# A change to a kernel

A Trainium2 kernel in raw Bass. Each change is traced through the code before it is run; then its result is given, and at the end why.

## The inputs

From the reference program:

~~~python
D_MODEL = 1024
BATCH = 1
SEQ = 512
DEPTH = 2
MEM_LEN = 256
MIX_WIDTH = D_MODEL
A_WIDTH = MIX_WIDTH // 2
HGRN_HEAD_DIM = 128
HGRN_HEADS = A_WIDTH // HGRN_HEAD_DIM
HGRN_CHUNK = 64
B_WIDTH = MIX_WIDTH - A_WIDTH
CONV_WIDTH = 31
C_WIDTH = MIX_WIDTH // 2
MOBA_HEAD_DIM = 64
MOBA_HEADS = C_WIDTH // MOBA_HEAD_DIM
MOBA_BLOCK = 256
MOBA_TOPK = 3
MOBA_QCHUNK = 64
D_WIDTH = MIX_WIDTH - C_WIDTH
SGU_CHUNK = 128
SGU_GROUPS = 4
SGU_GROUP_DIM = D_WIDTH // SGU_GROUPS
XA_HEADS = 4
XA_HEAD_DIM = D_MODEL // XA_HEADS
FFN_HIDDEN = ((-(-8 * D_MODEL // 3) + 255) // 256) * 256
EVEN_IN = 4 * A_WIDTH + 2 * B_WIDTH
ODD_IN = 3 * C_WIDTH + 2 * D_WIDTH
N_EVEN = (DEPTH + 1) // 2
N_ODD = DEPTH // 2
EPS = 1e-6
_first_inputs = first_inputs
_narrow_inputs = first_inputs
DEPTH_2 = 1
DIFF_HEADS = 4
DIFF_HEAD_DIM = 64
DIFF_QK = DIFF_HEADS * 2 * DIFF_HEAD_DIM
DIFF_V = DIFF_HEADS * 2 * DIFF_HEAD_DIM
RWKV_HEAD_DIM = 64
RWKV_WIDTH = D_MODEL // 2
DECAY_RANK = 64
def setup_inputs(seed=0):
    out = dict(first_inputs(seed))
    for name, value in second_inputs(seed + 1).items():
        if name != "x":
            out[name + "_2"] = value
    for name, value in third_inputs(seed + 2).items():
        if name != "x":
            out[name + "_3"] = value
    return out
def setup_inputs(seed=0):
    import zlib
    import numpy as np
    out = dict(_drawn_inputs(seed))
    spreads = {}
    factors = {}
    for name, (base, spread) in spreads.items():
        noise = np.random.default_rng([zlib.crc32(name.encode()), seed]).standard_normal(out[name].shape)
        drawn = base * np.exp(spread * noise) if base else spread * noise
        out[name] = jnp.asarray(drawn.astype(out[name].dtype))
    for name, factor in factors.items():
        out[name] = (out[name] * factor).astype(out[name].dtype)
    return out
~~~

## The kernel

This version passes the check below. Parts that the changes do not touch are left out, as marked.

~~~python
import math
from contextlib import ExitStack
import numpy as np
import concourse.bass as bass
from concourse import mybir
F32 = mybir.dt.float32
F32R = mybir.dt.float32r
U32 = mybir.dt.uint32
ALU = mybir.AluOpType
ACT = mybir.ActivationFunctionType
AX = mybir.AxisListType
P = 128
S = 512
TT = S // P
D = 1024
KT = D // P
MEM = 256
# ... lines 18 to 99 left out
class Steps:
    def __init__(self, eng, sem, names, sems):
        self.eng, self.sem, self.names, self.sems, self.n, self.seen = eng, sem, names, sems, 0, 0
    def do(self, ins, name=None):
        ins.then_inc(self.sem, 1)
        self.n = self.n + 1
        if name is not None:
            self.names[name] = (self.sem, self.n)
    def settle(self):
        if self.seen is not self.n:
            self.eng.wait_ge(self.sem, self.n)
            self.seen = self.n
    def wait(self, *names):
        for name in names:
            sem, n = self.names[name] if name in self.names else self.names["unknown"]
            self.eng.wait_ge(self.sems.get(sem.name, sem), n)
def program(nc, io, names):
    ctx = ExitStack()
    with ctx:
        def sb(name, shape, dt=F32):
            return ctx.enter_context(nc.sbuf_tensor(name, shape, dt))
        sems = {}
        def sem(name):
            sems[name] = ctx.enter_context(nc.semaphore(name))
            return sems[name]
        X = sb("X", [P, KT, S])
# ... lines 126 to 129 left out
        A = sb("A", [P, 38, S])
        VEC = sb("VEC", [P, NVEC])
        CST = sb("CST", [P, NCONST])
        SD = sb("SD", [P, S])
        SM = sb("SM", [P, 160])
        PS = ctx.enter_context(nc.psum_tensor("PS", [P, 8, S], F32))
        TAB = nc.dram_tensor("bias_by_distance", [4, 384], F32, kind="Internal").ap()
        raw_full = [sem(f"raw_full{i}") for i in range(RAW)]
# ... lines 138 to 143 stand in the diff
        MH = YH[:, 0:4, :].rearrange("p a (b c) -> p (a b) c", c=MEM)
        ML = YL[:, 0:4, :].rearrange("p a (b c) -> p (a b) c", c=MEM)
        def vec(name, k=0, n=1):
            return VEC[:, VCOL[name] + k:VCOL[name] + k + n]
        def cst(name, rows=P, k=0, n=None):
            n = dict(CONSTS)[name] if n is None else n
            return CST[0:rows, CCOL[name] + k:CCOL[name] + k + n]
        ident, ones, ones64 = cst("ident"), cst("ones"), cst("ones64")
        def T(i, n=None):
            return A[:, i, :] if n is None else A[:, i:i + n, :]
        def W2(i, n):
            return A[:, i:i + n, :].rearrange("p a b -> p (a b)")
        def bank(b, cols=S, rows=P, base=0):
            return PS[base:base + rows, b, 0:cols]
        mm = nc.tensor.matmul
        evac = [0]
        def unit_passes(out, hi, lo, xh, xl, first, last):
            mm(out, hi, xh, start=first, stop=False)
            mm(out, hi, xl, start=False, stop=False)
            return mm(out, lo, xh, start=False, stop=last)
        def pe_tile(pe, u, e, slot, b, xh, xl, cols):
            pe.wait_ge(split_done, u + 1)
            pe.wait_ge(banks_free, e + 1)
            for k in range(KT):
                last = unit_passes(bank(b, cols), WH[:, slot, k * P:(k + 1) * P], WL[:, slot, k * P:(k + 1) * P],
                                   xh[:, k, 0:cols], xl[:, k, 0:cols], k == 0, k == KT - 1)
            last.then_inc(unit_done, 1)
        def pe_start(pe, st, ready, u, e, xs, cols=S):
            pe.wait_ge(split_done, u + 2)
            pe.wait_ge(banks_free, e + 2)
            for k in range(KT):
                st.wait(f"{ready}.lo{k}")
                for j, (xh, xl) in enumerate(xs):
                    c = slice(k * P, (k + 1) * P)
                    last = unit_passes(bank((e + j) % 4, cols), WH[:, (u + j) % SPLIT, c], WL[:, (u + j) % SPLIT, c],
                                       xh[:, k, 0:cols], xl[:, k, 0:cols], k == 0, k == KT - 1)
                    if k == KT - 1:
                        last.then_inc(unit_done, 1)
        def pe_linear(pe, st, ready, u0, e0, xh, xl, cols, n):
            xh, xl = (XH, XL) if xh is None else (xh, xl)
            first = 0
            if ready is not None:
                pe_start(pe, st, ready, u0, e0, [(xh, xl), (xh, xl)], cols)
                for j in range(2, 4):
                    pe_tile(pe, u0 + j, e0 + j, (u0 + j) % SPLIT, (e0 + j) % 4, xh, xl, cols)
                first = 1
            if n // 4 > first:
                with pe.Fori(first, n // 4) as i:
                    for j in range(4):
                        pe_tile(pe, u0 + i * 4 + j, e0 + i * 4 + j, (u0 + j) % SPLIT, (e0 + j) % 4, xh, xl, cols)
            for j in range(n // 4 * 4, n):
                pe_tile(pe, u0 + j, e0 + j, (u0 + j) % SPLIT, (e0 + j) % 4, xh, xl, cols)
        def each_tile(eng, st, n, e0, u0, take, steps=0):
# ... lines 197 to 212 left out
        class Linear:
            def __init__(self, name, dst=None, func=ACT.Copy, xh=None, xl=None, cols=S, n=None, ready=None, add=None,
                         scale=1.0, alpha=None, pre=(), squares=None, total=False, u_off=0):
# ... lines 216 to 236 left out
            def vector(self, dve, st):
# ... lines 238 to 241 left out
                for j in range(KT + 1):
                    if j < KT:
                        dve.wait_ge(unit_done, U0[self.name] + j + 1)
                        x, b = X[:, j, :], bank((self.e0 + j) % 4)
                        if self.alpha is None:
                            ins = nc.vector.tensor_tensor(x, x, b, ALU.add)
                        else:
                            ins = nc.vector.scalar_tensor_tensor(out=x, in0=x, scalar=self.alpha, in1=b, op0=ALU.mult, op1=ALU.add)
                        ins.then_inc(banks_free, 1)
                    if j >= 2 and (self.squares is not None or self.total):
                        term = lambda q: T(self.squares + q) if self.squares is not None else X[:, q, :]
                        if self.squares is not None:
                            st.wait(f"{self.name}.sq{j - 1}")
# ... lines 255 to 258 left out
        class Pairs:
# ... lines 260 to 265 left out
            def tensor(self, pe, st):
# ... lines 267 to 271 left out
                first = 0 if self.ready is None else 1
# ... lines 273 to 293 left out
            def vector(self, dve, st):
# ... lines 295 to 298 left out
                with dve.Fori(0, self.n // 2) as i:
                    for j in range(2):
# ... lines 301 to 306 left out
                        else:
                            nc.vector.tensor_tensor(SG[:, j, :], SG[:, j, :], other, ALU.mult).then_inc(pair_products, 1)
# ... lines 309 to 311 left out
        SG = sb("SG", [P, 4, S])
        pair_products = sem("pair_products")
        class TokenMajor:
# ... lines 315 to 338 left out
            def scalar(self, act, st):
# ... lines 340 to 342 left out
                for h in range(self.halves):
                    e = self.e0 + h * self.tiles
                    act.wait_ge(unit_done, self.u0 + 4 * h + 4)
                    for t in range(self.tiles):
                        nc.scalar.activation(self.dst(self.h0 + h, t), bank((e + t) % 4), ACT.Copy).then_inc(banks_free, 1)
            def vector(self, dve, st):
                pass
        class Down:
# ... lines 351 to 369 left out
            def scalar(self, act, st):
                act.wait_ge(banks_free, 4 + self.e0)
                for k in range(NH):
# ... lines 373 to 375 left out
                    st.do(nc.scalar.activation(YH[:, self.hslot(k), :], T(k), ACT.Copy), f"{self.name}.hi{k}")
            def vector(self, dve, st):
# ... lines 378 to 382 left out
                for j in range(KT):
# ... lines 384 to 387 left out
                    if self.alpha is None:
                        nc.vector.tensor_tensor(X[:, j, :], X[:, j, :], bank(j), ALU.add).then_inc(banks_free, 1)
                    else:
                        nc.vector.scalar_tensor_tensor(out=X[:, j, :], in0=X[:, j, :], scalar=self.alpha, in1=bank(j),
                                                       op0=ALU.mult, op1=ALU.add).then_inc(banks_free, 1)
        class Stage:
            def __init__(self, **fns):
                self.fns = fns
                self.e = evac[0]
                PLAN.append(self)
            def run(self, role, eng, st):
# ... lines 399 to 404 stand in the diff
                return xc(i) if center else groups[g][k]
            def tensor(pe, st, e):
                if not stream:
                    pe.wait_ge(banks_free, 4 + e)
# ... lines 409 to 417 stand in the diff
                        if g >= 2:
                            st.wait(f"{id}.xc{sum(len(x) for x in groups[:g - 1]) - 1}")
                        for k, t in enumerate(tiles):
                            if stream:
                                pe.wait_ge(banks_free, e - KT + 5 + k)
                            if arrive is not None:
                                st.wait(arrive(k))
                            last = mm(bank(b0 + g % 2, cols), sums, t, start=(k == 0), stop=(k == len(tiles) - 1))
                        st.do(last, f"{id}.mean{g}")
                    if g >= 1 or not center:
# ... lines 428 to 441 stand in the diff
                st.wait(*[id + ".in"] * (id + ".in" in names))
                i = 0
                for g, tiles in enumerate(groups):
                    for k in range(len(tiles)):
                        if squared or (summed is not None and not center):
                            continue
                        if stream:
                            act.wait_ge(banks_free, e - KT + 5 + k)
                        if arrive is not None:
                            st.wait(arrive(k))
                        if center:
# ... lines 453 to 464 stand in the diff
                if center:
                    for g, tiles in enumerate(groups):
                        st.wait(f"{id}.mean{g}")
                        for k, t in enumerate(tiles):
# ... lines 469 to 481 stand in the diff
        NR = sb("NR", [P, 2, S])
        def split(id, tiles, hi, lo, ready=None):
            def scalar(act, st, e):
                for k, t in enumerate(tiles):
                    if ready is not None:
                        st.wait(ready(k))
                    st.do(nc.scalar.activation(hi[:, k, :], t, ACT.Copy), f"{id}.hi{k}")
            def vector(dve, st, e):
# ... lines 490 to 495 left out
        def split_hi_tiles(id, tiles, hi, ready, bias=None):
            def scalar(act, st, e):
                for k, t in enumerate(tiles):
                    st.wait(ready(k))
                    if bias is not None:
                        st.do(nc.scalar.activation(t, t, ACT.Identity, bias=vec(bias, k)), f"{id}.biased{k}")
                        st.settle()
                    st.do(nc.scalar.activation(hi[:, k, :], t, ACT.Copy), f"{id}.hi{k}")
# ... lines 504 to 507 left out
        def rmsnorm(id, gain, src=None, hi=None, lo=None, cols=S, s0=0, summed=None, stream=False, arrive=None, squared=False):
            src = [X[:, k, :] for k in range(KT)] if src is None else src
            hi, lo = (XH, XL) if hi is None else (hi, lo)
            if cols == S:
                sq = lambda i: T(s0 + i)
            else:
                v = A[:, s0:s0 + 4, :].rearrange("p a (b c) -> p (a b) c", c=cols)
                sq = lambda i: v[:, i, :]
            def apply(st, g, k, x, rstd):
                st.do(nc.vector.scalar_tensor_tensor(out=sq(k), in0=x, scalar=vec(gain, k), in1=rstd,
                                                     op0=ALU.mult, op1=ALU.mult), f"{id}.y{k}")
                if k >= 1:
                    split_lo_tile(st, id, k - 1, sq(k - 1), hi, lo)
                if k == KT - 1:
                    split_lo_tile(st, id, k, sq(k), hi, lo)
            colnorm(id, [src], D, "eps6", False, apply, sq, None, cols=cols, summed=summed, stream=stream,
                    arrive=arrive, squared=squared, b0=-2 if stream else 4)
            split_hi_tiles(id, [sq(k) for k in range(KT)], hi, ready=lambda k: f"{id}.y{k}")
        def layernorm(id, gain, bias, split_it=True, summed=None, stream=False, arrive=None):
            def apply(st, g, k, x, rstd):
                st.do(nc.vector.scalar_tensor_tensor(out=X[:, k, :], in0=x, scalar=vec(gain, k), in1=rstd,
                                                     op0=ALU.mult, op1=ALU.mult), f"{id}.y{k}")
                if split_it and k >= 2:
                    split_lo_tile(st, id, k - 2, X[:, k - 2, :], XH, XL)
                if split_it and k == KT - 1:
                    split_lo_tile(st, id, k - 1, X[:, k - 1, :], XH, XL)
                    split_lo_tile(st, id, k, X[:, k, :], XH, XL)
            tiles = [X[:, k, :] for k in range(KT)]
            colnorm(id, [tiles], D, "eps5", True, apply, lambda i: T(i), lambda i: T(8 + i), summed=summed, stream=stream,
                    arrive=arrive, b0=0 if stream else 4)
            if split_it:
                split_hi_tiles(id, tiles, XH, ready=lambda k: f"{id}.y{k}", bias=bias)
            else:
                def scalar(act, st, e):
                    for k, t in enumerate(tiles):
                        st.wait(f"{id}.y{k}")
                        st.do(nc.scalar.activation(t, t, ACT.Identity, bias=vec(bias, k)), f"{id}.biased{k}")
                Stage(scalar=scalar)
        class Attention:
            def __init__(self, id, heads, keys, score, value, outd, dst, comps=1, scale=1.0, ptile=0, nkeys=4, lam=None, nsub=1, prob=None, pt=None):
                self.id, self.heads, self.keys, self.score, self.value, self.outd, self.dst = id, heads, keys, score, value, outd, dst
                self.comps, self.scale, self.nkeys, self.lam, self.nsub = comps, scale, nkeys, lam, nsub
                self.ptiles = (lambda n: A[:, ptile + n, :]) if prob is None else prob
                pt0 = ptile + 8 if pt is None else pt
                self.pts = [A[:, pt0:pt0 + 4, :], SG]
# ... lines 553 to 556 left out
            def tensor(self, pe, st):
                pe.wait_ge(banks_free, 4 + self.e)
                st.wait(*[self.id + ".in"] * (self.id + ".in" in names))
                n = self.heads * self.comps
                for m in range(n + 1):
                    if m < n:
                        for i in range(TT):
# ... lines 564 to 567 left out
                    if m >= 1 and m % self.comps == 0:
                        h = m // self.comps - 1
                        for i in range(TT):
# ... lines 571 to 575 left out
                            for j in range(self.keys(i)):
                                last = nc.tensor.transpose(PS[:, 4 + i % 2, j * P:(j + 1) * P],
                                                           self.ptiles(4 * (self.comps * (h % 2)) + i)[:, j * P:(j + 1) * P], ident)
# ... lines 579 to 581 left out
                self.outputs(st, self.heads - 1)
            def outputs(self, st, h):
                for i in range(TT):
                    st.wait(f"{self.id}.pt{h}.{i}")
                for s in range(self.nsub):
# ... lines 587 to 590 left out
                    base, rows = self.outd(h)
                    for j in range(self.nkeys):
                        c0 = j * P if self.nkeys == TT and self.keys(0) == 1 else 0
                        last = mm(PS[base:base + rows, ob, c0:S], self.value(h, j, s), self.pts[h % 2][:, j, c0:S],
                                  start=(j == 0), stop=(j == self.nkeys - 1))
                    st.do(last, f"{self.id}.pv{h}.{s}")
            def scalar(self, act, st):
                st.settle()
                n = self.heads * self.comps
                for m in range(n + 1):
                    if m < n:
                        for i in range(TT):
# ... lines 603 to 605 left out
                            st.do(nc.scalar.activation(self.prob(m, i), bank(i, self.keys(i) * P), ACT.Exp,
                                                       bias=SM[:, (m % 2) * 4 + i:(m % 2) * 4 + i + 1], scale=self.scale,
# ... lines 608 to 618 left out
            def vector(self, dve, st):
                st.settle()
                n = self.heads * self.comps
                for m in range(n + 1):
                    if m < n:
                        for i in range(TT):
                            st.wait(f"{self.id}.sc{m}.{i}")
                            mx = SM[:, (m % 2) * 4 + i:(m % 2) * 4 + i + 1]
                            st.settle()
                            st.do(nc.vector.tensor_reduce(mx, bank(i, self.keys(i) * P), AX.X, ALU.max, negate=True))
                            if self.scale != 1.0:
                                st.settle()
                                st.do(nc.vector.tensor_scalar(mx, mx, self.scale, None, ALU.mult))
                            names[f"{self.id}.max{m}.{i}"] = (vector_steps, st.n)
                        for i in range(TT):
                            st.wait(f"{self.id}.exp{m}.{i}")
                            c, h = m % self.comps, m // self.comps
                            s = SM[:, 8 + (m % 2) * 4 + i:9 + (m % 2) * 4 + i]
                            r = SM[:, 16 + (m % 2) * 4 + i:17 + (m % 2) * 4 + i]
                            st.settle()
                            st.do(nc.vector.reciprocal(r, s))
# ... lines 640 to 653 left out
                self.take(st, self.heads - 1)
                names[f"{self.id}.done"] = (vector_steps, st.n)
            def take(self, st, h):
                for s in range(self.nsub):
                    st.wait(f"{self.id}.pv{h}.{s}")
                    base, rows = self.outd(h)
                    ob = 6 + (h * self.nsub + s) % 2
                    st.do(nc.vector.tensor_copy(self.dst(h, s), PS[base:base + rows, ob, :]), f"{self.id}.o{h}.{s}")
        def at(i):
            return lambda j: A[:, bass.ds(i + j, 1), :]
        def mark(name, engine="vector"):
            def f(eng, st, e):
                names[name] = (st.sem, st.n)
# ... lines 667 to 672 left out
        def dma(id, dst, src, ready=(), settle=True):
            k = nload[0]
            nload[0] += 1
            def f(act, st, e):
                act.wait_ge(banks_free, 4 + e)
                st.wait(*ready)
                act.dma_start(dst, src).then_inc(loads[k], 16)
                names[id] = (loads[k], 16)
# ... lines 681 to 688 stand in the diff
            rmsnorm(f"xn{l}", f"norm_xattn{l}", summed=("l0.out.sum", "l1.out.sum")[l])
            def early(act, st, e):
                act.wait_ge(banks_free, 4 + e)
                st.wait(f"x{l}.clear")
                if l == 0:
                    st.do(a_.activation(A[:, 20:22, :], SG[:, 0:2, :], ACT.Copy))
                for t in range(2):
                    st.do(a_.activation(T(24 + 2 * t), SG[:, 2 + t, :], ACT.Copy), f"x{l}.early")
            Stage(scalar=early)
            k0 = 4 if l == 0 else 0
            Linear(f"x{l}.k", dst=lambda j: KM[:, bass.ds(j + k0, 1), :], xh=MH, xl=ML, cols=MEM)
# ... lines 700 to 705 left out
            Attention(f"xa{l}", 4, lambda i: 2, score, lambda h, j, s: W2(24 + 2 * j, 2)[:, h * 256 + s * P:h * 256 + (s + 1) * P],
                      lambda h: (0, P), lambda h, s: T(28 + 2 * h + s), scale=1.0 / 16, nkeys=2, nsub=2)
            split(f"xo{l}", [T(28 + k) for k in range(KT)], XH, XL, ready=lambda k: f"xa{l}.o{k // 2}.{k % 2}")
            Linear(f"x{l}.o", add=True, ready=f"xo{l}", squares=0)
        def early_values(l):
            TokenMajor(f"x{l}.va", 1, lambda h, t: SG[:, 2 + t, :], MH, ML, tiles=2)
# ... lines 712 to 714 left out
        dma("reset0", T(36), io["reset"])
        memt = A[:, 28:32, :].rearrange("p a (b c) -> p (a b) c", c=MEM)
        rmsnorm("n0", "norm_mix0")
        LB = 24
        def lower_bounds(st):
            r = [vec("lb", 4 * i, 4) for i in range(3)]
            m = SM[:, LB + 12:LB + 16]
# ... lines 722 to 725 left out
            for i in range(3):
                st.do(v.tensor_tensor(SM[:, LB + 4 * i:LB + 4 * i + 4], r[i], m, ALU.subtract), "lb.centred")
        vs(lower_bounds)
        def lb_exp(act, st, e):
            st.wait("lb.centred")
            st.do(a_.activation(SM[:, LB:LB + 12], SM[:, LB:LB + 12], ACT.Exp), "lb.exp")
        Stage(scalar=lb_exp)
        def lb_ratio(st):
            st.wait("lb.exp")
            m = SM[:, LB + 12:LB + 16]
            st.do(v.tensor_tensor(m, SM[:, LB:LB + 4], SM[:, LB + 4:LB + 8], ALU.add))
            st.settle()
            st.do(v.tensor_tensor(m, m, SM[:, LB + 8:LB + 12], ALU.add))
            st.settle()
            st.do(v.reciprocal(m, m))
            st.settle()
            st.do(v.tensor_tensor(SM[:, LB:LB + 4], SM[:, LB:LB + 4], m, ALU.mult))
            st.settle()
            st.do(v.tensor_scalar(SM[:, LB + 4:LB + 8], SM[:, LB:LB + 4], -1.0, 1.0, ALU.mult, ALU.add))
        vs(lb_ratio)
        def mem_squares(act, st, e):
            act.wait_ge(mem_loaded, 16)
            sq = A[:, 32:36, :].rearrange("p a (b c) -> p (a b) c", c=MEM)
            for k in range(KT):
                st.do(a_.activation(sq[:, k, :], memt[:, k, :], ACT.Square), f"mem.sq{k}")
# ... lines 751 to 754 left out
        def depthwise(st, src, dst, taps, w, b, n, k0=0, first=None, last=0):
# ... lines 756 to 820 left out
        def h_turn_pe(pe, st, e):
            pe.wait_ge(banks_free, 4 + e)
            st.wait("h.scaled")
            for n in range(8):
                h, src = n // 2, (16, 0)[n % 2]
# ... lines 826 to 870 left out
        def h_vec(dve, st, e):
            for h in range(4):
# ... lines 873 to 883 left out
                for c in range(1, 7):
                    st.settle()
                    st.do(v.scalar_tensor_tensor(out=S2[:, (c + 1) * P:(c + 2) * P], in0=S2[:, c * P:(c + 1) * P],
                                                 scalar=SM[:, DEC + 8 * h + c:DEC + 8 * h + c + 1], in1=kv(c),
                                                 op0=ALU.mult, op1=ALU.add))
                names[f"h.state{h}"] = (vector_steps, st.n)
        def h_act(act, st, e):
            for h in range(4):
                st.wait(f"h.o{h}")
                st.do(a_.activation(T(16 + h), bank(6 + h % 2), ACT.Copy), f"h.out{h}")
        Stage(tensor=h_pe, vector=h_vec, scalar=h_act)
        mark("ho.in", "scalar")
        def h_apply(st, g, k, x, rstd):
            st.do(v.scalar_tensor_tensor(out=x, in0=x, scalar=vec("hgrn_out_norm", g), in1=rstd, op0=ALU.mult, op1=ALU.mult))
# ... lines 898 to 901 left out
        def c_apply(st, g, k, x, rstd):
            st.do(v.scalar_tensor_tensor(out=x, in0=x, scalar=vec("conv_ln_g", k), in1=rstd, op0=ALU.mult, op1=ALU.mult), f"cl.y{k}")
        colnorm("cl", [[T(4 + k) for k in range(4)]], 512, "eps6", True, c_apply, lambda i: T(24 + i), lambda i: T(8 + i), b0=0)
        def c_silu(act, st, e):
            for k in range(4):
                st.wait(f"cl.y{k}")
                st.do(a_.activation(T(8 + k), T(8 + k), ACT.Silu, bias=vec("conv_ln_b", k)), f"y0.{4 + k}")
# ... lines 909 to 915 left out
        rmsnorm("n1", "norm_mix1", s0=24, stream=True)
        dma("sgu_w", T(36), io["sguw"])
        dma("sgu_b", T(37)[0:1, :], io["sgub"])
# ... lines 919 to 921 left out
        def causal_score(q0, k0):
            def score(h, c, i, out):
                b = 64 * (h % 2)
                mm(out, A[b:b + 64, q0 + h // 2, i * P:(i + 1) * P], A[b:b + 64, k0 + h // 2, 0:(i + 1) * P], start=True, stop=False)
                return mm(out[:, i * P:(i + 1) * P], ident, cst("cadd"), start=False, stop=True)
            return score
        Attention("moba", 8, lambda i: i + 1, causal_score(12, 16), lambda h, j, s: T(20 + j)[:, h * 64:(h + 1) * 64],
                  lambda h: (64 * (h % 2), 64), lambda h, s: A[64 * (h % 2):64 * (h % 2) + 64, 32 + h // 2, :], scale=0.125)
        def z_apply(st, g, k, x, rstd):
            st.do(v.scalar_tensor_tensor(out=x, in0=x, scalar=vec("sgu_ln_g", g), in1=rstd, op0=ALU.mult, op1=ALU.mult))
            st.settle()
            st.do(v.tensor_scalar(x, x, vec("sgu_ln_b", g), None, ALU.add), f"z.{g}")
        colnorm("zn", [[T(28 + g)] for g in range(4)], P, "eps6", True, z_apply, lambda i: T(16 + i), lambda i: T(12 + i), b0=0)
        def sgu_mask(st):
            st.wait("sgu_w")
            for g in range(4):
                st.do(v.tensor_tensor(T(36)[:, g * P:(g + 1) * P], T(36)[:, g * P:(g + 1) * P], cst("causalT"), ALU.mult), "sgu.w")
        vs(sgu_mask)
        def sgu_pe(pe, st, e):
            for g in range(4):
                st.wait(f"z.{g}")
# ... lines 943 to 949 stand in the diff
                st.wait(f"z.copied{g}")
# ... lines 951 to 968 stand in the diff
              ready=lambda k: "moba.done" if k < 4 else f"z.mixed{k - 4}")
        mark("x1.clear", "vector")
        Linear("l1.out", add=True, ready="y1", squares=0)
        xattn(1)
        rmsnorm("fn1", "norm_ffn1", summed="x1.o.sum")
        ffn(1)
        def to_residual(id, gain):
            def apply(st, g, k, x, rstd):
                st.do(v.scalar_tensor_tensor(out=X[:, k, :], in0=x, scalar=vec(gain, k), in1=rstd, op0=ALU.mult, op1=ALU.mult), f"{id}.x{k}")
            return apply
        allx = [X[:, k, :] for k in range(KT)]
        colnorm("end1", [allx], D, "eps6", False, to_residual("end1", "final_norm"), lambda i: T(24 + i), None, stream=True, b0=-2)
        layernorm("li", "ln_in_g", "ln_in_b", arrive=lambda k: f"end1.x{k}")
        dma("spill", io["spill"], X[:], ready=["li.lo7"])
        dma("onehot", T(30)[0:32, 0:384], io["onehot"], ready=["li.lo7"])
        dma("rel", T(31)[0:32, 0:4], io["rel"])
        dma("lamv", T(29)[:, 0:256], io["lam"])
        Linear("s.q", dst=at(12), ready="li", pre=["li.lo7"], scale=0.125)
# ... lines 987 to 992 left out
        def t5_act(act, st, e):
            st.wait("t5.g")
            st.do(a_.activation(T(28)[0:4, 0:384], PS[0:4, 0, 0:384], ACT.Copy), "t5.row")
        Stage(tensor=t5_pe, scalar=t5_act)
        dma("t5.out", TAB, T(28)[0:4, 0:384], ready=["t5.row"])
        BT = W2(36, 2).rearrange("p (h c) -> p h c", h=4)
        dma("t5.in", BT, bass.AP(tensor=TAB.tensor, offset=0, ap=[[1, P], [384, 4], [1, 256]]), ready=["t5.out"])
        def t5_mask(st):
            st.wait("t5.in")
            for h in range(4):
                st.do(v.tensor_tensor(BT[:, h, P:2 * P], BT[:, h, P:2 * P], cst("caddR"), ALU.add), "t5.masked")
        LAM = 40
        def lam_dots(st):
# ... lines 1006 to 1009 left out
            st.do(v.tensor_reduce(SM[:, LAM:LAM + 2], T(29)[:, 256:384].rearrange("p (a b) -> p a b", b=64), AX.X, ALU.add), "lam.dots")
        vs(lam_dots)
        def lam_exp(act, st, e):
            st.wait("lam.dots")
            st.do(a_.activation(SM[:, LAM:LAM + 2], SM[:, LAM:LAM + 2], ACT.Exp), "lam.exp")
        Stage(scalar=lam_exp)
        def lam_diff(st):
            st.wait("lam.exp")
            st.do(v.tensor_tensor(SM[:, LAM + 2:LAM + 3], SM[:, LAM:LAM + 1], SM[:, LAM + 1:LAM + 2], ALU.subtract))
            st.settle()
            st.do(v.tensor_scalar(SM[:, LAM + 2:LAM + 3], SM[:, LAM + 2:LAM + 3], LAMBDA0, None, ALU.add))
            st.do(v.tensor_scalar(SM[:, LAM + 3:LAM + 4], vec("subln_g"), 1.0 - LAMBDA0, None, ALU.mult))
# ... lines 1022 to 1024 left out
        def diff_score(h, c, i, out):
            b = 64 * c
            mm(out, A[b:b + 64, 12 + h, i * P:(i + 1) * P], A[b:b + 64, 16 + h, 0:(i + 1) * P], start=True, stop=False)
            if i >= 2:
                mm(out[:, 0:(i - 1) * P], bcast(ident[0:32, 31:32], P), bcast(T(31)[0:32, h:h + 1], (i - 1) * P), start=False, stop=False)
# ... lines 1030 to 1110 left out
        def rw_lora_act(act, st, e):
            st.wait("rw.p12")
            st.do(a_.activation(A[0:64, 12, :], A[0:64, 12, :], ACT.Tanh), "rw.tanh")
            st.wait("rw.p13")
            st.do(a_.activation(T(13), T(13), ACT.Sigmoid))
            upa_act(act, st, 0)
            st.wait("rw.p3")
            for j in range(4):
                st.wait(f"rw.zmm{j}")
                st.do(a_.activation(T(14 + j), bank(j), ACT.Sigmoid, bias=vec("w0", j)), f"rw.w{j}")
            st.wait("rw.p7")
            for j in range(4):
                st.wait(f"rw.amm{j}")
                st.do(a_.activation(T(18 + j), bank(4 + j), ACT.Sigmoid, bias=vec("a0", j)), f"rw.a{j}")
            st.wait("rw.kk3")
# ... lines 1126 to 1129 left out
            st.wait("rw.kmax")
            st.do(a_.activation(W2(22, 4), W2(22, 4), ACT.Sqrt), "rw.knorm")
        def rw_lora_pe(pe, st, e):
            round_pe(pe, st, 0)
            pe.wait_ge(banks_free, up_frees(0))
            st.wait("lora", "rw.tanh")
# ... lines 1136 to 1140 left out
            st.wait("rw.w3")
            round_pe(pe, st, 1)
            st.wait("rw.a3")
            round_pe(pe, st, 2)
            pe.wait_ge(banks_free, up_frees(2))
            for j in range(4):
                st.wait(f"rw.sq{j}")
                st.do(mm(bank(j), ones64, T(22 + j), start=True, stop=True), f"rw.ksum{j}")
            pe.wait_ge(banks_free, up_frees(3))
            for j in range(4):
                st.wait(f"rw.rk{j}")
                st.do(mm(bank(4 + j), ones64, T(34 + j), start=True, stop=True), f"rw.rksum{j}")
            st.wait("rw.kmax")
            round_pe(pe, st, 3)
            st.wait("rk.v")
# ... lines 1156 to 1159 left out
        def rw_keys(dve, st, e):
            st.wait("rw.w3", "reset1")
# ... lines 1162 to 1167 left out
            st.wait("rw.a3", "rw.amm3")
# ... lines 1169 to 1176 left out
            for j in range(4):
                st.wait(f"rw.ksum{j}")
                st.do(v.tensor_scalar(T(22 + j), bank(j), 1e-24, None, ALU.max), "rw.kmax")
            for j in range(4):
                st.wait(f"rw.rksum{j}")
                st.do(v.tensor_tensor(T(34 + j), T(8 + j), bank(4 + j), ALU.mult), "rk.v")
            st.wait("rw.knorm")
# ... lines 1184 to 1207 left out
        def p1_dve(dve, st, e):
            def exponents(j):
                E = EX[j % 2]
                if j == 1:
                    st.wait("rk.out")
# ... lines 1213 to 1280 left out
        def scores_pe(st, t, g):
            i = f"r{t}.{g}"
            G2 = GS[g][2]
            heads = heads_of(g)
# ... lines 1285 to 1309 left out
        def scores_dve(st, t, g):
# ... lines 1311 to 1315 left out
            if t == 0:
                st.wait("ma.out1", "gb.out", "rk.out")
# ... lines 1318 to 1327 left out
        def solve_pe(st, t, g, step):
            i, B = f"r{t}.{g}", 4 * g
            heads = heads_of(g)
# ... lines 1331 to 1336 left out
            def apply(L, name):
                for n in range(4):
                    last = mm(PS[:, B + 2 + n // 2, (n % 2) * 256:(n % 2 + 1) * 256], blk(L, n), rhs(n, 0, 256), start=True, stop=True)
                st.do(last, i + name)
# ... lines 1341 to 1415 left out
        def state_pe(st, t):
            for cc in range(2):
                n, r = 2 * t + cc, 64 * cc
                rows = slice(r, r + 64)
# ... lines 1420 to 1427 left out
                for h in range(8):
# ... lines 1429 to 1431 left out
                    mm(o, T(4 + j)[rows, c], T(8 + j)[rows, c], start=True, stop=False)
                    if h == 0:
                        st.wait(f"u{n}")
                    last = mm(o, T(18 + j)[rows, c], UT[rows, slot(h), :], start=False, stop=True)
# ... lines 1436 to 1445 left out
        def state_dve(st, t):
            for cc in range(2):
                n, r = 2 * t + cc, 64 * cc
                rows = slice(r, r + 64)
                st.wait(f"u.mm{n}")
                st.settle()
                st.do(v.tensor_tensor(UT[rows].rearrange("p (w j) c -> p w j c", w=2), RHS[rows, :, 64:P].rearrange("p (w j) c -> p w j c", w=2),
                                      PS[rows, 5:7, 0:256].rearrange("p w (j c) -> p w j c", j=4), ALU.add), f"u{n}")
                if n == 0:
                    st.do(v.memset(SD[:], 0.0))
                st.settle()
                d = SM[:, DCY:DCY + 32].rearrange("p (j c) -> p j c", j=4)[:, :, n:n + 1].to_broadcast([P, 4, 64])
# ... lines 1458 to 1463 left out
        def rw_pe(pe, st, e):
            for t in range(TT):
                scores_pe(st, t, 0)
                scores_pe(st, t, 1)
                st.wait(f"r{t}.1.rhs")
                for step in range(STEPS):
                    for g in range(2):
                        solve_pe(st, t, g, step)
                state_pe(st, t)
        def rw_act(act, st, e):
            for t in range(TT):
                scores_act(st, t, 0)
                scores_act(st, t, 1)
# ... lines 1477 to 1482 stand in the diff
            for t in range(TT):
                scores_dve(st, t, 0)
                scores_dve(st, t, 1)
                for step in range(STEPS):
                    for g in range(2):
                        solve_dve(st, t, g, step)
# ... lines 1489 to 1503 stand in the diff
            st.do(v.scalar_tensor_tensor(out=x, in0=x, scalar=vec("lnx_g", g), in1=rstd, op0=ALU.mult, op1=ALU.mult))
            st.settle()
            st.do(v.scalar_tensor_tensor(out=x, in0=x, scalar=vec("lnx_b", g), in1=T(34 + g), op0=ALU.add, op1=ALU.add))
            st.settle()
            st.do(v.tensor_tensor(x, x, bank(g), ALU.mult), f"yb.{g}")
        colnorm("gn", [[T(26 + j)] for j in range(4)], 64, "epsx", True, gn_apply, lambda i: T(i), lambda i: T(18 + i), sums=ones64)
# ... lines 1510 to 1516 stand in the diff
                if r == 7:
                    pe.wait_ge(banks_free, up_frees(5))
                ups_pe(pe, st, r)
        def upb_act(act, st, e):
            gates_act(act, st, 7, lambda n: SG[:, n, :])
        def upb_dve(dve, st, e):
            st.wait("ma.in", "gb.in0", "gb.in1")
            for r in range(4, 8):
                ups_dve(dve, st, r, (lambda n: SG[:, n, :]) if r == 7 else (lambda n: T(GB[r - 4][n])), lambda q: T(4 + q))
        Stage(tensor=upb_pe, scalar=upb_act, vector=upb_dve)
        evac[0] += 16
        dma("unspill", X[:], io["spill"], ready=["yb.ready"])
# ... lines 1529 to 1534 left out
        layernorm("end2", "ln2_g", "ln2_b", split_it=False, stream=True)
        rmsnorm("tn", "norm_g3", s0=24, arrive=lambda k: f"end2.biased{k}")
        dma("spill3", io["spill3"], X[:], ready=["end2.biased7"])
# ... lines 1538 to 1540 left out
        def gif_act(act, st, e):
# ... lines 1542 to 1544 left out
            st.do(a_.activation(IG[0:4, :], PS[0:4, b, :], ACT.Identity, bias=vec("ml_bi")[0:4, :]))
            st.do(a_.activation(FL[0:4, :], PS[32:36, b, :], ACT.Copy))
            st.do(a_.activation(FX[0:8, :], PS[64:72, b, :], ACT.Copy))
            st.settle()
            st.do(a_.activation(FL[0:4, :], FL[0:4, :], ACT.Identity, bias=vec("ml_bf")[0:4, :]), "gif.f")
            st.do(a_.activation(FX[0:8, :], FX[0:8, :], ACT.Identity, bias=vec("fox_bf")[0:8, :]), "gif.x")
            st.settle()
            for t, n, r in ((35, 4, FL), (36, 8, FX)):
# ... lines 1553 to 1555 left out
                st.do(a_.activation(x, x, ACT.Exp, scale=-1.0))
                st.settle()
                st.do(a_.activation(x, x, ACT.Ln, bias=cst("one")[0:n, :]), f"gif.ln{n}")
# ... lines 1559 to 1596 left out
        def ml_cols_pe(pe, st, e):
            pe.wait_ge(banks_free, 4 + e)
            st.wait("ml.rows", "ml.qk")
# ... lines 1600 to 1602 left out
        def ml_cols_act(act, st, e):
            st.wait("ml.cols")
# ... lines 1605 to 1699 left out
        def pool_windows(st):
            for g in range(4):
                src = [T(2 * g), T(2 * g + 1)]
                for lv in range(g + 1):
# ... lines 1704 to 1709 left out
                    src = dst
# ... lines 1711 to 1740 left out
        def pool_act(act, st, e):
            st.wait("pd.ready")
            act.wait_ge(unit_done, U0["t.pool"] + 2)
            for k in range(KT):
                a_.activation(T(8 + k), bank(k), ACT.Copy, scale=vec("pool_scale", k)).then_inc(banks_free, 1)
# ... lines 1746 to 1777 left out
        def _(sp):
            xin = io["xT"].rearrange("(k p) t -> p k t", p=P)
            sp.dma_start(X[:], xin).then_inc(params, 16)
            sp.dma_start(CST[:], io["consts"]).then_inc(params, 16)
            sp.dma_start(VEC[:], io["vecs"]).then_inc(params, 16)
# ... lines 1783 to 1786 left out
            sp.dma_start(memv, io["memT"].rearrange("(k p) t -> p k t", p=P)).then_inc(mem_loaded, 16)
# ... lines 1788 to 1795 left out
        def _(pool):
            def unit(u, fill, j, guard):
# ... lines 1798 to 1800 left out
                nc.gpsimd.tensor_tensor(WH[:, j % SPLIT, :], RW[:, j, :], cst("one").to_broadcast([P, D]), ALU.mult).then_inc(split_hi, 1)
# ... lines 1802 to 1894 left out
def laid_out(inputs):
    i = {k: np.asarray(a) for k, a in inputs.items()}
    lora = np.zeros((P, D), np.float32)
# ... lines 1898 to 1905 left out
def declare(nc, arrays):
    io = {n: nc.dram_tensor(f"in_{n}", a.shape, mybir.dt.from_np(a.dtype), kind="ExternalInput").ap() for n, a in arrays.items()}
    io["outT"] = nc.dram_tensor("out_T", (D, S), F32, kind="ExternalOutput").ap()
    for n in ("spill", "spill3"):
        io[n] = nc.dram_tensor(n, (P, KT, S), F32, kind="Internal").ap()
    io["spill_gates"] = nc.dram_tensor("spill_gates", (P, 6, S), F32, kind="Internal").ap()
    io["spill_rk"] = nc.dram_tensor("spill_rk", (P, 4, S), F32, kind="Internal").ap()
    return io
def kernel(**inputs):
# ... lines 1915 to 1918 left out
    for counting in (True, False):
        nc = _bacc.Bacc("TRN2", target_bir_lowering=False, num_devices=1, dynamic_dma_scratch_size=1024)
        io = declare(nc, arrays)
        names["unknown"] = (nc.alloc_semaphore("unknown"), 1)
# ... lines 1923 to 1927 left out
~~~

## The check

Each version is built for the chip and then run in the instruction-level simulator with its race detector on. The run must end, and the outputs must be finite and agree with the reference within bounds. A version can fail by a data race, a semaphore race, a deadlock, NaN or inf, wrong values, a read of memory that it has not written, or a refusal by the build. The simulator fills memory that was never written with NaN and refuses most reads of bytes that still belong to an earlier tile.

## Change 1, to the kernel above

~~~diff
--- before.py
+++ after.py
@@ -138,6 +138,7 @@
         split_hi, split_done = sem("split_hi"), sem("split_done")
         unit_done = sem("unit_done")
         banks_free = sem("banks_free")
+        g2_loaded, rk_loaded = sem("g2_loaded"), sem("rk_loaded")
         params, mem_loaded = sem("params"), sem("mem_loaded")
         loads = [sem(f"load{i}") for i in range(24)]
         scalar_steps, vector_steps, tensor_steps = sem("scalar_steps"), sem("vector_steps"), sem("tensor_steps")
@@ -399,6 +400,8 @@
                 if role in self.fns:
                     st.settle()
                     self.fns[role](eng, st, self.e)
+        def bcast(ap, n):
+            return ap.to_broadcast([ap.shape[0], n])
         def colnorm(id, groups, n, eps, center, apply, sq, xc, sums=ones, cols=S, b0=4, summed=None, stream=False, arrive=None, squared=False):
             def src(g, k):
                 i = sum(len(x) for x in groups[:g]) + k
@@ -409,9 +412,12 @@
                 st.wait(*[id + ".in"] * (id + ".in" in names))
                 if summed is not None:
                     st.wait(summed)
-                    st.do(mm(bank(b0 if center else b0 + 2), sums, SD[:], start=True, stop=True), f"{id}.mean0" if center else f"{id}.var0")
                     if center:
+                        st.do(mm(bank(b0), sums, SD[:], start=True, stop=True), f"{id}.mean0")
                         squares(pe, st, 0)
+                    else:
+                        st.do(token_sums(0, SD[:], True, True), f"{id}.var0")
+                    spread(st)
                     return
                 for g, tiles in enumerate(groups):
                     if center:
@@ -428,14 +434,35 @@
                         squares(pe, st, g - 1 if center else g)
                 if center:
                     squares(pe, st, len(groups) - 1)
+                spread(st)
+            heads = 1 if sums is ones else 2
+            tiles_t = cols // P
+            ncol = len(groups) * tiles_t * heads
+            RS = SM[:, 104:104 + ncol]
+            def token_sums(g, x, first, last):
+                for t in range(tiles_t):
+                    c = (g * tiles_t + t) * heads
+                    ins = mm(PS[:, b0 + 2, c:c + heads], x[:, t * P:(t + 1) * P], sums[:, 0:P:P // heads],
+                             start=(first and g == 0 and t == 0), stop=(last and g == len(groups) - 1 and t == tiles_t - 1))
+                return ins
             def squares(pe, st, g):
                 i0 = sum(len(x) for x in groups[:g])
-                if g >= 2:
-                    st.wait(f"{id}.std{g - 2}")
                 for k in range(len(groups[g])):
                     st.wait(f"{id}.sq{i0 + k}")
-                    last = mm(bank(b0 + 2 + g % 2, cols), sums, sq(i0 + k), start=(k == 0), stop=(k == len(groups[g]) - 1))
+                    last = token_sums(g, sq(i0 + k), k == 0, k == len(groups[g]) - 1)
                 st.do(last, f"{id}.var{g}")
+            def spread(st):
+                st.wait(f"{id}.inv")
+                for g in range(len(groups)):
+                    if g >= 2:
+                        st.wait(f"{id}.rstd{g - 2}")
+                    for t in range(tiles_t):
+                        for q in range(heads):
+                            c = (g * tiles_t + t) * heads + q
+                            rows = P // heads
+                            last = mm(PS[q * rows:(q + 1) * rows, 4 + g % 2, t * P:(t + 1) * P], bcast(RS[:, c:c + 1], rows), ident,
+                                      start=True, stop=True)
+                    st.do(last, f"{id}.rep{g}")
             def scalar(act, st, e):
                 if not stream:
                     act.wait_ge(banks_free, 4 + e)
@@ -453,12 +480,8 @@
                             st.wait(f"{id}.xc{i}")
                         st.do(nc.scalar.activation(sq(i), src(g, k), ACT.Square), f"{id}.sq{i}")
                         i += 1
-                for g in range(len(groups)):
-                    st.wait(f"{id}.var{g}")
-                    if g >= 2:
-                        st.wait(f"{id}.rstd{g - 2}")
-                    st.do(nc.scalar.activation(NR[:, g % 2, 0:cols], bank(b0 + 2 + g % 2, cols), ACT.Sqrt,
-                                               bias=cst(eps), scale=1.0 / n), f"{id}.std{g}")
+                st.wait(f"{id}.var{len(groups) - 1}")
+                st.do(nc.scalar.activation(RS, PS[:, b0 + 2, 0:ncol], ACT.Sqrt, bias=cst(eps), scale=1.0 / n), f"{id}.std")
             def vector(dve, st, e):
                 dve.wait_ge(banks_free, 4 + e)
                 i = 0
@@ -469,13 +492,12 @@
                             st.do(nc.vector.scalar_tensor_tensor(out=xc(i), in0=bank(b0 + g % 2, cols), scalar=-1.0 / n,
                                                                  in1=t, op0=ALU.mult, op1=ALU.add), f"{id}.xc{i}")
                             i += 1
+                st.wait(f"{id}.std")
+                st.do(nc.vector.reciprocal(RS, RS), f"{id}.inv")
                 for g, tiles in enumerate(groups):
-                    st.wait(f"{id}.std{g}")
-                    st.settle()
-                    st.do(nc.vector.reciprocal(NR[:, g % 2, 0:cols], NR[:, g % 2, 0:cols]))
-                    st.settle()
+                    st.wait(f"{id}.rep{g}")
                     for k in range(len(tiles)):
-                        apply(st, g, k, src(g, k), NR[:, g % 2, 0:cols])
+                        apply(st, g, k, src(g, k), bank(4 + g % 2, cols))
                     st.settle()
                     names[f"{id}.rstd{g}"] = (vector_steps, st.n)
             Stage(tensor=tensor, scalar=scalar, vector=vector)
@@ -681,8 +703,6 @@
             Stage(scalar=f)
         def vs(f):
             Stage(vector=lambda dve, st, e: (dve.wait_ge(banks_free, 4 + e), f(st)))
-        def bcast(ap, n):
-            return ap.to_broadcast([ap.shape[0], n])
         v, a_ = nc.vector, nc.scalar
         def xattn(l):
             KM = A[:, 20:24, :].rearrange("p a (b c) -> p (a b) c", c=MEM)
@@ -943,7 +963,7 @@
                 if g >= 2:
                     st.wait(f"z.copied{g - 2}")
                 for t in range(TT):
-                    last = nc.tensor.transpose(PS[:, 4 + g % 2, t * P:(t + 1) * P], T(12 + g)[:, t * P:(t + 1) * P], ident)
+                    last = nc.tensor.transpose(PS[:, 6 + g % 2, t * P:(t + 1) * P], T(12 + g)[:, t * P:(t + 1) * P], ident)
                 st.do(last, f"z.turned{g}")
             st.wait("sgu.w", "sgu_b")
             for g in range(4):
@@ -951,18 +971,18 @@
                 if g >= 2:
                     st.wait(f"z.mixed{g - 2}")
                 for t in range(TT):
-                    o = PS[:, 6 + g % 2, t * P:(t + 1) * P]
+                    o = PS[:, 4 + g % 2, t * P:(t + 1) * P]
                     mm(o, T(16 + g)[:, t * P:(t + 1) * P], T(36)[:, g * P:(g + 1) * P], start=True, stop=False)
                     last = mm(o, ones[0:1, :], T(37)[0:1, g * P:(g + 1) * P], start=False, stop=True)
                 st.do(last, f"z.mix{g}")
         def sgu_act(act, st, e):
             for g in range(4):
                 st.wait(f"z.turned{g}")
-                st.do(a_.activation(T(16 + g), bank(4 + g % 2), ACT.Copy), f"z.copied{g}")
+                st.do(a_.activation(T(16 + g), bank(6 + g % 2), ACT.Copy), f"z.copied{g}")
         def sgu_dve(dve, st, e):
             for g in range(4):
                 st.wait(f"z.mix{g}")
-                st.do(v.tensor_tensor(T(24 + g), T(24 + g), bank(6 + g % 2), ALU.mult), f"z.mixed{g}")
+                st.do(v.tensor_tensor(T(24 + g), T(24 + g), bank(4 + g % 2), ALU.mult), f"z.mixed{g}")
         Stage(tensor=sgu_pe, scalar=sgu_act, vector=sgu_dve)
         early_values(1)
         split("y1", [T(32 + k) for k in range(4)] + [T(24 + k) for k in range(4)], XH, XL,
@@ -1477,6 +1497,10 @@
                 for step in range(STEPS):
                     for g in range(2):
                         solve_act(st, t, g, step)
+                if t == TT - 1:
+                    act.dma_start(SG[:, 3, :], io["lora"][:, S:2 * S]).then_inc(g2_loaded, 16)
+                    act.dma_start(A[:, 34:38, :], io["spill_rk"]).then_inc(rk_loaded, 16)
+                    names["g2"], names["rk.in"] = (g2_loaded, 16), (rk_loaded, 16)
                 st.wait(f"y.mm{t}")
                 st.do(a_.activation(A[:, 26:30, t * P:(t + 1) * P], PS[:, 5, :].rearrange("p (j c) -> p j c", j=4), ACT.Copy), f"y{t}")
         def rw_dve(dve, st, e):
@@ -1489,15 +1513,13 @@
                 state_dve(st, t)
         Stage(tensor=rw_pe, scalar=rw_act, vector=rw_dve)
         mark("gn.in", "scalar")
-        dma("rk.in", A[:, 34:38, :], io["spill_rk"], ready=["y.mm3"])
         dma("gb.in0", A[:, 14:18, :], io["spill_gates"][:, 0:4, :], ready=["y.mm3"])
         dma("gb.in1", A[:, 30:32, :], io["spill_gates"][:, 4:6, :], ready=["y.mm3"])
         dma("ma.in", A[:, 4:12, :], io["spill3"], ready=["y.mm3"])
-        dma("g2", T(22), io["lora"][:, S:2 * S], ready=["y.mm3"])
         def rw_gate_pe(pe, st, e):
             st.wait("g2", "y3")
             for j in range(4):
-                st.do(mm(bank(j), T(22)[:, j * P:(j + 1) * P], T(13), start=True, stop=True), f"rw.g{j}")
+                st.do(mm(bank(j), SG[:, 3, j * P:(j + 1) * P], T(13), start=True, stop=True), f"rw.g{j}")
         Stage(tensor=rw_gate_pe)
         def gn_apply(st, g, k, x, rstd):
             st.wait(f"rw.g{g}", "rk.in")
@@ -1510,7 +1532,7 @@
         split("yb", [T(18 + k) for k in range(4)], YH[:, 4:8, :], YL[:, 4:8, :], ready=lambda k: f"yb.{k}")
         GB = [(14, 15), (16, 17), (30, 31)]
         def upb_pe(pe, st, e):
-            st.wait("gn.std3")
+            st.wait("gn.std")
             gates_pe(pe, st, 7)
             st.wait("yb.ready")
             for r in range(4, 8):
~~~

### Trace

1. Hunks in order.
 - New semaphores `g2_loaded` and `rk_loaded`.
 - `bcast` moves ahead of `colnorm`.
 - The `colnorm` PE code: the variance becomes per-token columns in bank `b0 + 2`, the root lands in `SM[:, 104:104 + ncol]`, and `spread` rebuilds it in bank `4 + g % 2`.
 - Scalar: one `.std` per norm. Vector: one reciprocal `.inv`, and `apply` takes `bank(4 + g % 2, cols)` instead of `NR`.
 - SGU: the transposes move to banks 6/7 and the mixes to banks 4/5.
 - `rw_act` issues two DMAs early, into `SG[:, 3, :]` and `A[:, 34:38, :]`. Two later `dma` calls go, and the gate matmul reads `SG[:, 3]`.
 - `gn.std3` becomes `gn.std`.

2. Token sums. For `heads = 1`, `sums[:, 0:P:P // heads]` is column 0; for `heads = 2` it is columns 0 and 64. The output is [128 tokens, heads], with the contraction over features. An eight-tile norm with cols = 512 has c = 0..3 and ncol = 4. `gn` has 4·4·2 = 32 columns, so RS ends at 136 of 160. Where `DCY` and `DEC` sit in `SM` is left out.

3. Do the flags hold up with one `start` per bank? It is set only for k = 0, g = 0, t = 0. The Trainium skill's PSUM page says this clears the bits of the whole bank over the written quadrants. The later columns then find clear bits, overwrite on k = 0 and add on k = 1..7. M is 128, so all quadrants are covered. The sums are right.

4. Spread. The stationary operand is `bcast(RS[:, c:c + 1], rows)` and the moving one is `ident`, so out[m, n] = RS[n], the value for token n on every row. For `gn`, q = 0 fills rows 0–63 and q = 1 rows 64–127, matching the 64-row heads. Each matmul is a complete group, so a cleared bit harms nothing. The visible applies pair an SBUF `x` with one PSUM `in1`, which VectorE may read.

5. Order inside one norm. Scalar waits for `var{last}`, vector for `.std`, PE for `.inv`, vector for `.rep{g}`. For g = 2, `spread` waits for `rstd0`, recorded after a `settle`, before rewriting bank 4. With b0 = 4 and centring, bank 4 also held the mean. The `.xc` reads precede `.inv` on `vector_steps`, so the rewrite is ordered within that norm. No cycle shows: PE issues every `var` before it waits for `.inv`.

6. The new fact is lifetime. `NR` was SBUF, so PSUM was idle while `apply` ran. Now bank 4 (and 5) is read by VectorE until the last tile's apply. Which PE writes of banks 4/5 can start earlier than that?

7. SGU: after `zn`, transposes go to `6 + g % 2` while later groups still read 4/5. `z.mix0` into bank 4 is issued after the wait for `z.3` in the transpose loop, and `z.3` follows every zn apply. That pair is ordered.

8. `rmsnorm` followed by Linear: Linear tiles use `(e + j) % 4`, banks 0–3, disjoint from 4/5. The norms `cl` and `zn` put means in banks 0/1 and reps in 4/5, and each `spread` waits for its own `.inv`, later on the vector queue than earlier applies.

9. Back-to-back norms with `arrive`: `tn` after `end2` has no mean. Its var goes to bank 6, and its rep waits for `tn.inv`. Now `li` after `end1`. `end1` is `colnorm("end1", [allx], ..., stream=True, b0=-2)`: one group of eight tiles, var in bank 0, rep in bank 4 + 0 = 4. Its apply runs k = 0..7, each writing X[:, k, :] from `bank(4)` and named `end1.x{k}`.

10. `layernorm("li", "ln_in_g", "ln_in_b", arrive=lambda k: f"end1.x{k}")` leaves `stream` False, so `b0=0 if stream else 4` gives 4, with center True. Its PE loop for g = 0 runs `st.wait(arrive(k))`, then `mm(bank(b0 + g % 2, cols), sums, t, start=(k == 0), ...)`. At k = 0 the wait is for `end1.x0` alone and the target is bank 4.

11. Does another wait hold that matmul back? `pe.wait_ge(banks_free, 4 + e)` counts evacuations of the residual, all of them before `end1` finished squaring. `li.in` is not marked in the printed lines. `g >= 2` is false. `summed` is None. PE's last act in `end1` was `rep0`, which precedes the applies. Nothing waits for `end1.rstd0` or `end1.x7`.

12. By hand: VectorE finishes x0 and increments `vector_steps`. PE is released and writes all 512 columns of bank 4 with `start=True`. VectorE meanwhile starts x1, reading bank 4 on all partitions, with x2..x7 still to come. Then PE waits for x1 and adds X1, and so on. The replicated 1/rms is replaced by column sums. The PSUM page calls TensorE-write with VectorE-read on one bank and quadrant a collision. Before the change `li` wrote bank 4 while the applies read SBUF, so this pair is new.

13. Remaining places. The early DMAs into `SG[:, 3]` and `A[:, 34:38]` run before `y.mm3` with no `settle`; what the solve keeps there is left out. `gates_pe(7)` after `gn.std` can run before vector reads rep2/rep3 in banks 4/5; its banks are also left out. `rw_gate_pe` waits for `g2`, which names the new semaphore, and `gn_apply` waits for `rk.in`, so those reads follow their loads.

14. Weighing: the sums, the spread and the semaphore chain are right. The `end1`/`li` pair is on every schedule an unordered write and read of bank 4, and would also give wrong values. The race detector should report it first, during the run: a PSUM data race.

Verdict before the run: it fails with a data race (chance of passing: 4 in 100).

### Result

The version failed with a data race.

~~~text
PsumBankConflict: PSUM bank conflict (core 0): PE WRITE(PS) and the earlier DVE READ(PS) both use PSUM bank 4, partitions 0-31, and nothing orders them: the earlier instruction is DVE instruction #837 and engine PE is only synchronized with DVE instructions through #833.
Prior Instruction I-5025 : DVE TensorScalarPtr out=[dt.float32@X_set+2048:[[4096, 128], [1, 512]]] in=[dt.float32@X_set+2048:[[4096, 128], [1, 512]], dt.float32@VEC_set+60:[[414, 128], [1, 1]], dt.float32@PS_set+2048:[[4096, 128], [1, 512]]] op0=AluOpType.mult reverse0=False op1=AluOpType.mult reverse1=False apply_transpose=False is_tensor_scalar_addr=False is_scalar_tensor_tensor=True is_tensor_tensor_scan=False negate_second_output=False  update:S[vector_steps]++1
Current Instruction I-12936 :  PE Matmult wait:S[vector_steps]>=737 out=[dt.float32@PS_set+2048:[[4096, 128], [1, 512]]] in=[dt.float32@X_set:[[4096, 128], [1, 512]], dt.float32@CST_set+128:[[1796, 128], [1, 128]]] start_tensor_calc=True stop_tensor_calc=False tile_size=(128, 128) tile_position=(0, 0) 
~~~

## Trying a fix

Steps 10 to 12 found this: `li`'s PE write of bank 4 waits `vector_steps>=737`, reaching DVE #833, while a later `end1` apply, #837, reads that bank. The repair moves `li` to banks 0/2. Step 13's `gates_pe` wait, possibly the same slip, becomes `gn.rstd3`.

~~~diff
--- before.py
+++ after.py
@@ -557,5 +557,5 @@
             tiles = [X[:, k, :] for k in range(KT)]
             colnorm(id, [tiles], D, "eps5", True, apply, lambda i: T(i), lambda i: T(8 + i), summed=summed, stream=stream,
-                    arrive=arrive, b0=0 if stream else 4)
+                    arrive=arrive, b0=0 if stream or arrive else 4)
             if split_it:
                 split_hi_tiles(id, tiles, XH, ready=lambda k: f"{id}.y{k}", bias=bias)
@@ -1533,5 +1533,5 @@
         GB = [(14, 15), (16, 17), (30, 31)]
         def upb_pe(pe, st, e):
-            st.wait("gn.std")
+            st.wait("gn.rstd3")
             gates_pe(pe, st, 7)
             st.wait("yb.ready")
~~~

The mean of `li` now fills bank 0 while `end1` reads bank 4. Bank 0's earlier root read precedes `end1.x0`, and `rep0` of `li` waits for `li.inv`, after those applies. Waiting for `gn.rstd3` adds no cycle, since the gate matmuls are issued before it. The remaining risk is hidden: left-out solve lines may still use `SG[:, 3]` or tiles 34 to 37 when the early DMAs write them. Chance of passing: 70 in 100.

The patched version passed the check.

The run confirms that moving the mean and variance of `li` to banks 0 and 2 cures the reported fault; the patched version was not run on a chip. The overlap with `end1` stays. The `gn.rstd3` hunk guesses at left-out lines and was not tested alone: it is order that the message does not call for, and gives up any overlap of `gates_pe(pe, st, 7)` with the last `gn` applies.

## Why change 1 failed

The rule is in the message and the Trainium skill's PSUM page: two engines that access one bank and quadrant at the same time collide, and here nothing orders the two accesses, so they may meet. There a TensorE write against a VectorE read raises an error and spoils the read; here the overwritten scale would also be wrong. A run on a chip would be exposed to both (none was made). Before the change the applies read `NR` in SBUF, so the same matmul met no reader.

The trace in hindsight. The forecast was right. Steps 9 to 12 decided it: the pair, the bank and the lone `end1.x0` wait match the message. Step 11 is false where it says "Nothing waits for `end1.rstd0` or `end1.x7`": `li`'s own k = 7 matmul waits for `end1.x7` through `arrive`. What holds is that nothing does so before the k = 0 matmul. Step 6 is false where it says "PSUM was idle while `apply` ran": `gn_apply` already read `bank(g)`, and by step 12 `li` wrote bank 4 during `end1`'s applies; what holds is that the 1/rms operand was outside PSUM. Step 13's two doubts rested on left-out lines. The patched version keeps the early DMAs and passed with the race detector on, but what the solve keeps there is not printed and no chip was run; it moves the wait before `gates_pe` to `gn.rstd3`, so its run does not answer that doubt.

To carry over. When a change moves an operand from SBUF into a PSUM bank, follow that bank to its last reader and check that the next stage's first matmul into it is ordered after that reader, by its own wait or by a chain of others, and not just after the first tile it consumes.
